# A change to a kernel

A Trainium2 kernel in Tile. Each change is traced through the code before it is run; then its result is given, and at the end why.

## The inputs

From the reference program:

~~~python
D_MODEL = 1024
BATCH = 1
SEQ = 1024
DEPTH = 1
CHUNK = 64
Q_BLOCK = 128
MEM_LEN = 256
EPS = 1e-6
MLA_HEADS = 4
MLA_Q_RANK = 256
MLA_KV_RANK = 128
MLA_NOPE = 64
MLA_ROPE = 32
MLA_V = 128
ROPE_THETA = 10000.0
FOX_HEADS = 4
FOX_DIM = 64
CHK_HEADS = 4
CHK_DIM = 64
CHK_LEFT = 8
BAND = (CHK_LEFT + 1) * CHUNK
REL_MAX = 128
REL_SIZE = (CHUNK - 1) + REL_MAX + 1
A_WIDTH = MLA_HEADS * MLA_V
B_WIDTH = FOX_HEADS * FOX_DIM
C_WIDTH = CHK_HEADS * CHK_DIM
MIX_WIDTH = A_WIDTH + B_WIDTH + C_WIDTH
IN_SIZES = (MLA_Q_RANK, MLA_KV_RANK, MLA_ROPE,
            B_WIDTH, B_WIDTH, B_WIDTH, FOX_HEADS,
            C_WIDTH, C_WIDTH, C_WIDTH)
IN_WIDTH = sum(IN_SIZES)
IN_SPLIT_POINTS = tuple(int(v) for v in np.cumsum(IN_SIZES)[:-1])
CROSS_HEADS = 4
CROSS_DIM = 128
CROSS_WIDTH = CROSS_HEADS * CROSS_DIM
FFN_HIDDEN = ((-(-(8 * D_MODEL) // 3) + 255) // 256) * 256
DEPTH_2 = 2
N_A = DEPTH_2 // 2
N_B = DEPTH_2 - N_A
EXPAND = 2
A_WIDTH_2 = EXPAND * D_MODEL
def setup_inputs(seed=0):
    out = dict(first_inputs(seed))
    for name, value in second_inputs(seed + 1).items():
        if name != "x":
            out[name + "_2"] = value
    return out
def setup_inputs(seed=0):
    import zlib
    import numpy as np
    out = dict(_drawn_inputs(seed))
    spreads = {}
    factors = {'norm_cross': 8.0,
     'norm_mem': 8.0,
     'norm_g_2': 4.283,
     'ada_b_2': 3.867,
     'a_scale_2': 3.146,
     'kv_norm_g_2': 8.0,
     'kv_ada_b_2': 8.0,
     'b_sinks_2': 50.548,
     'rel_bias_2': 3.385}
    for name, (base, spread) in spreads.items():
        noise = np.random.default_rng([zlib.crc32(name.encode()), seed]).standard_normal(out[name].shape)
        drawn = base * np.exp(spread * noise) if base else spread * noise
        out[name] = jnp.asarray(drawn.astype(out[name].dtype))
    for name, factor in factors.items():
        out[name] = (out[name] * factor).astype(out[name].dtype)
    return out
~~~

## The kernel

This version passes the check below. Parts that the changes do not touch are left out, as marked.

~~~python
from contextlib import ExitStack, contextmanager, nullcontext
import concourse.bass as bass
import concourse.tile as tile
from concourse import mybir
from concourse._compat import with_exitstack
F32 = mybir.dt.float32
F32R = mybir.dt.float32r
BF16 = mybir.dt.bfloat16
AF = mybir.ActivationFunctionType
ALU = mybir.AluOpType
AX = mybir.AxisListType
PSUM = bass.MemoryType.PSUM
DRAM = bass.MemoryType.DRAM
S = 1024
HW = 512
# ... lines 16 to 29 left out
def run(*gens):
    for g in gens:
        for _ in g:
            pass
def chain(*gens):
    for g in gens:
        yield from g
def weave(main, fill=None, rate=0.0, bg=(), every=1, lower=nullcontext):
    credit, n = 0.0, 0
    bg = list(bg)
    for t in main:
        yield t
        credit = min(credit + t * rate, 4.0)
        while fill is not None and credit > 0:
            with lower():
                u = next(fill, DONE)
            if u is DONE:
                fill = None
                break
            if u is None:
                break
            credit -= u
            yield u
        n += 1
        if n % every == 0:
            for g in list(bg):
                try:
                    next(g)
                except StopIteration:
                    bg.remove(g)
    for g in bg:
        run(g)
# ... lines 62 to 67 left out
def mix(main, bg, every=1):
    for n, t in enumerate(main, 1):
        yield t
        if n % every == 0:
            next(bg, None)
@with_exitstack
def tile_net(ctx: ExitStack, tc: tile.TileContext, I: dict, out: bass.AP, dbg=None):
    nc = tc.nc
    V, A, G, T = nc.vector, nc.scalar, nc.gpsimd, nc.tensor
    def dump(name, ap):
        if dbg is not None and name in dbg:
            nc.sync.dma_start(out=dbg[name], in_=ap)
    cst = ctx.enter_context(tc.tile_pool(name="cst", bufs=1))
    tmpp = ctx.enter_context(tc.tile_pool(name="tmpp", bufs=3))
    smp = ctx.enter_context(tc.tile_pool(name="smp", bufs=23))
    wp = ctx.enter_context(tc.tile_pool(name="wp", bufs=3))
# ... lines 84 to 88 left out
    lane, tmps = [None], [0]
    @contextmanager
    def on(name, priority=0):
        old, lane[0] = lane[0], name
        with tc.high_priority(priority) if priority else nullcontext():
            yield
        lane[0] = old
    def tmp(name="tmp"):
        tmps[0] += 1
        second = tmps[0] % 5 in (1, 3) if lane[0] is None else lane[0] == "fill"
        return tmpp.tile([128, 528], F32, tag="tmp2" if second else "tmp", name=name, bufs=2 if second else 3)
# ... lines 100 to 102 left out
    def wide(name="wd"):
# ... lines 104 to 123 left out
    def load_w(upto):
        while wpos[0] < min(upto, len(wlist)):
            key, src, n, _ = wlist[wpos[0]]
            raw = wp.tile([128, 1024], F32, tag="wraw", name="wraw", bufs=2)
# ... lines 128 to 131 left out
    def split_w(upto):
        while wpos[1] < min(upto, len(wlist)):
            load_w(wpos[1] + 2)
            key, src, n, own = wlist[wpos[1]]
            raw = wraw.pop(key)
            if own is not None:
                wh, wl = wown[own](), wown[own]()
            else:
                wh = wp.tile([128, 1024], F32R, tag="wh", name="wh")
# ... lines 141 to 199 left out
    plan("kv_k", I["w_kv_k"])
    plan("kv_v", I["w_kv_v"])
    for t in range(8):
        plan(("q", t), I["b_w_in"][t])
        plan(("bz", t), I["b_w_in"][8 + t])
# ... lines 205 to 210 left out
        for f in range(NPART):
            plan(("bo", f, e), I["b_w_out"][f, :, 768:1024], 256)
    def split(h, l, src):
        A.activation(out=h, in_=src, func=AF.Copy)
# ... lines 215 to 222 stand in the diff
    ident = cst.tile([128, 128], F32, name="ident")
    nc.sync.dma_start(out=ident, in_=I["k_ident"])
    vec = cst.tile([128, NVEC], F32, name="vec")
    nc.sync.dma_start(out=vec, in_=I["vec"])
    ones = cst.tile([128, 128], F32, name="ones")
    V.memset(ones, 1.0)
# ... lines 229 to 231 left out
    V.tensor_copy(out=identb, in_=ident)
    ada = cst.tile([128, 64], F32, name="ada")
# ... lines 234 to 236 left out
    class Norm:
        def __init__(self, n, width=HW, eng=None, scale=None):
            self.n, self.width, self.eng, self.acc = n, width, eng or V, None
            self.scale = scale
        def add(self, a, i=0):
            kw = {} if self.scale is None else {"scale": self.scale(i)}
            if self.acc is None:
                self.acc = tmpp.tile([128, HW], F32, tag="acc", name="acc", bufs=3)[:, :self.width]
                A.activation(out=self.acc, in_=a, func=AF.Square, **kw)
                return
            sq = tmp("sq")[:, :self.width]
            A.activation(out=sq, in_=a, func=AF.Square, **kw)
            self.eng.tensor_tensor(out=self.acc, in0=self.acc, in1=sq, op=ALU.add)
        def total(self):
# ... lines 251 to 257 stand in the diff
        def per_token(self, cols, rows):
            r = rsqrt(self.total(), self.n)
            V.tensor_copy(out=cols, in_=r)
            spread(r, rows)
# ... lines 262 to 265 left out
        V.tensor_scalar(out=v, in0=ss, scalar1=1.0 / n, scalar2=eps, op0=ALU.mult, op1=ALU.add)
        return v
    def power(v):
        r = small(v.shape[-1], "nr")
        G.tensor_tensor(out=r, in0=v, in1=half[:, :v.shape[-1]], op=ALU.pow)
        return r
    def spread(r, o=None):
# ... lines 273 to 280 stand in the diff
        return o
    def apply_norm(a, r, gain, h, l, shift=None, eng=None):
        xn = tmp("xn")[:, :r.shape[-1]]
        (eng or V).tensor_tensor(out=xn, in0=a, in1=r, op=ALU.mult)
        if shift is None:
            A.activation(out=h, in_=xn, func=AF.Copy, scale=gain)
            V.scalar_tensor_tensor(out=l, in0=xn, scalar=gain, in1=h.bitcast(F32), op0=ALU.mult, op1=ALU.subtract)
        else:
            A.activation(out=xn, in_=xn, func=AF.Identity, scale=gain, bias=shift)
            split(h, l, xn)
    def g_apply(aps, r, gains, X, shifts=None, k0=0):
        for i, a in enumerate(aps):
            apply_norm(a, r, gains(i), X[0][:, k0 + i, :], X[1][:, k0 + i, :], None if shifts is None else shifts(i))
            yield 0.0
    def order(nf, tail=2):
# ... lines 296 to 298 left out
        t = list(range(max(nf - tail, 0), nf))
        return o + [(f, 0) for f in t] + [(f, 1) for f in t]
    def g_dense(wsel, seq, kt, X, evac, ps_of=None, k0=0, first=None):
        first = first or (lambda f: wsel(f)[0])
        for f, hf in seq:
            key, off = wsel(f)
            wh, wl = getw(key)
            ps = (ps_of or wide)()
            Xh, Xl = X[hf]
            for k in range(kt):
                sl = slice(off + k * 128, off + (k + 1) * 128)
                mm3(ps, wh[:, sl], wl[:, sl], Xh[:, k0 + k, :], Xl[:, k0 + k, :], k == 0, k == kt - 1)
                if k == kt - 1:
                    evac(f, hf, ps)
                if k == min(1, kt - 1):
                    ahead(first(f))
                yield 0.65
# ... lines 316 to 333 left out
    keep = keepst.enter_context(tc.tile_pool(name="keep", bufs=1))
# ... lines 335 to 344 left out
    xp = xist.enter_context(tc.tile_pool(name="xin", bufs=1))
    X = [(xp.tile([128, 8, HW], F32R, name=f"xih{hf}"), xp.tile([128, 8, HW], F32R, name=f"xil{hf}"))
# ... lines 347 to 350 left out
    def g_raw(src, n, gain, h, l, nm, cols, rows):
        w = HW // n
        for q in range(8 // n):
            t = ring.tile([128, n, w], F32, tag="ring", name="ring", bufs=RING)
            nc.sync.dma_start(out=t, in_=src(q))
            for e in range(n):
                k = q * n + e
                A.activation(out=h[:, k, :], in_=t[:, e, :], func=AF.Copy, scale=vc(gain, k))
                V.scalar_tensor_tensor(out=l[:, k, :], in0=t[:, e, :], scalar=vc(gain, k), in1=h[:, k, :].bitcast(F32),
# ... lines 360 to 365 stand in the diff
        yield from g_raw(lambda q: I["xT"][:, q:q + 1, hs(hf)], 1, "norm_mix", *X[hf], Norm(1024, eng=G),
                         rxt[:, 4 * hf:4 * hf + 4], rx[:, hs(hf)])
        V.tensor_tensor(out=rope[0:64, hs(hf)], in0=rope[0:64, hs(hf)], in1=rx[0:64, hs(hf)], op=ALU.mult)
        yield 0.0
    def evac_in(f, hf, ps):
        if f == 0:
            V.tensor_tensor(out=kpe[64:96, hs(hf)], in0=ps[0:32], in1=rope[0:32, hs(hf)], op=ALU.mult)
            t = tmp("rt")
            V.tensor_tensor(out=t[64:96, :HW], in0=ps[32:64], in1=rope[32:64, hs(hf)], op=ALU.mult)
            V.tensor_tensor(out=kpe[64:96, hs(hf)], in0=kpe[64:96, hs(hf)], in1=t[64:96, :HW], op=ALU.add)
            V.tensor_tensor(out=lf[64:68, hs(hf)], in0=ps[64:68], in1=rx[64:68, hs(hf)], op=ALU.mult)
            A.activation(out=lf[64:68, hs(hf)], in_=lf[64:68, hs(hf)], func=AF.Identity, bias=vc("f_bias")[64:68])
        elif f <= 3:
            V.tensor_tensor(out=cq[:, f - 1, hs(hf)], in0=ps, in1=rx[:, hs(hf)], op=ALU.mult)
        else:
            t = tmp("qkev")
            V.scalar_tensor_tensor(out=t[:, :HW], in0=ps, scalar=0.125 if f in (4, 5, 8, 9) else 1.0, in1=rx[:, hs(hf)],
                                   op0=ALU.mult, op1=ALU.mult)
            nc.sync.dma_start(out=d_qk[f - 4, :, hs(hf)], in_=t[:, :HW])
    def g_latent_norm():
        for hf in range(2):
            nm = Norm(256)
# ... lines 388 to 393 stand in the diff
                               (cqh[:, :, hs(hf)], cql[:, :, hs(hf)]))
            nm = Norm(128)
            nm.add(cq[:, 2, hs(hf)])
            yield 0.0
            r = nm.rstd()
# ... lines 399 to 401 left out
    def g_setup(pool):
# ... lines 403 to 410 left out
        V.tensor_copy(out=on33, in_=z33)
        V.tensor_copy(out=on33[0:1], in_=ones[0:1])
        V.tensor_copy(out=on33[32:33], in_=ones[0:1])
        yield 0.0
        ta = ya[:, 3, :]
        one4 = ones[64:68, 0:1]
        A.activation(out=ta[64:68], in_=lf[64:68], func=AF.Abs)
        yield 0.0
        V.tensor_copy(out=maskb, in_=mk)
        A.activation(out=ta[64:68], in_=ta[64:68], func=AF.Exp, scale=-1.0)
# ... lines 421 to 424 left out
        A.activation(out=ta[64:68], in_=ta[64:68], func=AF.Ln, bias=one4)
        bv = pool.tile([4, 384], F32, name="bv")
        V.tensor_copy(out=bv, in_=psb[:4, :384])
        V.tensor_scalar(out=bv, in0=bv, scalar1=psb[:4, 0:1], scalar2=None, op0=ALU.subtract)
        nc.sync.dma_start(out=d_bc, in_=bv.rearrange("h (o t) -> h o t", o=1).to_broadcast([4, 128, 384]))
        yield 0.0
        V.scalar_tensor_tensor(out=ta[64:68], in0=lf[64:68], scalar=0.0, in1=ta[64:68], op0=ALU.min, op1=ALU.subtract)
        V.tensor_scalar(out=ta[64:68], in0=ta[64:68], scalar1=-1.0, scalar2=None, op0=ALU.mult)
# ... lines 433 to 435 left out
        V.tensor_tensor_scan(out=lf[64:68], data0=one4.to_broadcast([4, S]), data1=ta[64:68], initial=0.0, op0=ALU.mult, op1=ALU.add)
# ... lines 437 to 442 left out
    def g_in_v(b):
        w = [getw(("in_v", b, 0)), getw(("in_v", b, 1))]
        for st in range(8):
            Xh, Xl = X[st // 4]
            tk = slice((st % 4) * 128, (st % 4) * 128 + 128)
            ps = wide()[:, :256]
            for k in range(8):
                wh, wl = w[k // 4]
# ... lines 451 to 464 left out
    with tc.tile_pool(name="ring", bufs=1) as ring:
# ... lines 466 to 481 left out
        run(weave(g_dense(inw, [(3, 0), (3, 1)], 8, X, evac_in), bg=[gm], every=2))
    seq = [(f, hf) for f in range(4, 12) for hf in range(2)]
    with tc.tile_pool(name="aset", bufs=1) as aset:
# ... lines 485 to 491 left out
        for i, (ps, o, bias) in enumerate(segs):
# ... lines 493 to 504 left out
        for i, (ps, o, _) in enumerate(segs):
# ... lines 506 to 511 left out
        V.reciprocal(out=sm[:, 0:1], in_=sm[:, 0:1])
# ... lines 513 to 585 left out
    def heads_attend(pool, heads, scale_of, scores, items_of, out_of, prep, late, live_max=4):
        tiles, bg = {}, [None, None]
# ... lines 588 to 592 left out
        def exps(row, st):
            segs, K, j0, nm = st
# ... lines 595 to 624 left out
        A.activation(out=t[a, :w], in_=ps[b, :w], func=AF.Copy)
        V.tensor_tensor(out=dst, in0=ps[a, :w], in1=t[a, :w], op=ALU.add)
    yb, yc = ya[:, 0:2, :], ya[:, 2:4, :]
    with tc.tile_pool(name="at", bufs=1, side="right") as at:
# ... lines 629 to 679 left out
        def mla_scores(h, b):
            (qh, ql), (kh, kl) = mq[h], mk_[h]
            K = 128 * (b + 1)
            qs = slice(b * 128, b * 128 + 128)
            segs, t = [], 0.0
            for o in range(0, K, 512):
# ... lines 686 to 689 left out
                last = o + w == K
# ... lines 691 to 715 left out
        def g_ckv():
            for f in range(8):
                wh, wl = getw(("ckv", f))
                ps = mmtile()[:, :256]
                for st in range(1 if f < 4 else 2):
                    for k in range(8):
                        sl = slice(k * 128, (k + 1) * 128)
                        if f < 4:
                            mm3(ps, wh[:, sl], wl[:, sl], mh[:, k, :], ml[:, k, :], k == 0, k == 7)
                        else:
                            tk = slice(st * 128, st * 128 + 128)
                            mm3(ps[:, tk], mh[:, k, tk], ml[:, k, tk], wh[:, sl], wl[:, sl], k == 0, k == 7)
                t = tmp("ckev")
# ... lines 729 to 731 left out
                else:
                    for st in range(2):
                        tk = slice(st * 128, st * 128 + 128)
                        A.activation(out=t[:, tk], in_=ps[:, tk], func=AF.Copy, scale=rmt[:, st:st + 1])
                    nc.sync.dma_start(out=d_cv[:, f - 4, :], in_=t[:, :256])
                yield 2.6
        def ysplit():
            return [[keep8("Y" + e, F32R).rearrange("p (a b) -> p a b", a=4) for e in "hl"] for hf in range(2)]
        def g_ynorm(src, nk, k0, Y):
            for hf in range(2):
                nm = Norm(nk * 128)
# ... lines 743 to 748 stand in the diff
        def g_wo(key, nf, kt, seq, src, dst, Y):
            t = {}
            def load(i):
                if i < len(seq):
                    f, hf = seq[i]
                    t[seq[i]] = tmpp.tile([128, HW], F32, tag="acc", name="xt", bufs=3)
# ... lines 755 to 761 left out
            yield from g_dense(lambda f: ((key, f // nf), (f % nf) * kt * 128), seq, kt, Y, evac, mmtile)
        fhf = [(f, hf) for f in range(8) for hf in range(2)]
        ops64 = {}
        def prep64(h):
# ... lines 766 to 770 left out
            vr = tmp("vr")[:, :HW].rearrange("p (t d) -> p t d", t=8)
# ... lines 772 to 796 left out
        def scores64(ps, h, qs, ks, more=()):
# ... lines 798 to 803 left out
        def fox_scores(h, b):
            K = 128 * (b + 1)
# ... lines 806 to 837 left out
        def chk_scores(h, b):
            j0 = max(0, b - 4)
            K = 128 * (b + 1 - j0)
# ... lines 841 to 871 left out
        def g_fill():
# ... lines 873 to 877 left out
            Y = ysplit()
            with tc.high_priority(-LOWER):
                run(g_ynorm(ya, 4, 0, Y))
            yield 0.2
            yield from g_wo("o_a", 2, 4, fhf, I["xT"], d_y1, Y)
            while ndone[0] < 32:
                yield None
            Y = ysplit()
            with tc.high_priority(-LOWER):
                run(g_ynorm(yb, 2, 4, Y))
            yield 0.2
            yield from g_wo("o_b", 4, 2, fhf, d_y1, d_x, Y)
# ... lines 890 to 892 left out
        lane[0] = "main"
        run(weave(heads_attend(at, range(12), lambda h: sc96 if h < 4 else 1.0,
                               lambda h, b: SCORES[h // 4](h, b), items_of, out_of, prep, start64, 5), fill, 0.5, lower=lambda: on("fill", LOWER)))
        lane[0] = None
        Y = ysplit()
        gy = g_ynorm(yc, 2, 6, Y)
        run(weave(fill, bg=[gy], every=2))
        run(gy)
    yast.close()
    fixst.close()
    lfst.close()
    xst, xres = ExitStack(), ExitStack()
    Xp = xst.enter_context(tc.tile_pool(name="Xp", bufs=2, side="right"))
    xpool = xres.enter_context(tc.tile_pool(name="xpool", bufs=1, side="right"))
    x = xpool.tile([128, 8, S], F32, name="x")
    for hf in range(2):
        for q in range(4):
            nc.sync.dma_start(out=x[:, 2 * q:2 * q + 2, hs(hf)], in_=d_x[:, 2 * q:2 * q + 2, hs(hf)])
    def Xtile():
        return (Xp.tile([128, 8, HW], F32R, tag="Xh", name="Xh"), Xp.tile([128, 8, HW], F32R, tag="Xl", name="Xl"))
    def xt(k, hf):
        return x[:, k, hs(hf)]
    class Residual:
        def __init__(self, norm=True, gate=None, eng=None, raw=None):
            self.nm = [Norm(1024, eng=eng), Norm(1024, eng=eng)] if norm else None
            self.gate, self.raw = gate, raw
        def __call__(self, f, hf, ps):
            if self.gate is None:
                V.tensor_tensor(out=xt(f, hf), in0=xt(f, hf), in1=ps, op=ALU.add)
            else:
                V.scalar_tensor_tensor(out=xt(f, hf), in0=ps, scalar=self.gate(f), in1=xt(f, hf),
                                       op0=ALU.mult, op1=ALU.add)
            if self.nm is not None:
                self.nm[hf].add(xt(f, hf), f)
            if self.raw is not None:
                self.raw(f, hf)
    def raw_split(f, hf, gains, X):
        A.activation(out=X[hf][0][:, f, :], in_=xt(f, hf), func=AF.Copy, scale=gains(f))
        V.scalar_tensor_tensor(out=X[hf][1][:, f, :], in0=xt(f, hf), scalar=gains(f),
# ... lines 932 to 936 left out
    def g_norm(nm, hf, gains, X, shifts=None):
        r = nm.rstd()
        yield 0.0
        yield from g_apply([xt(k, hf) for k in range(8)], r, gains, X, shifts)
    seqA, seqB = [(f, 0) for f in range(8)], [(f, 1) for f in range(8)]
    owc = lambda f: (("o_c", f // 4), (f % 4) * 256)
    X = [Xtile(), Xtile()]
    gn = lambda i: vc("norm_cross", i)
# ... lines 945 to 952 stand in the diff
    with tc.tile_pool(name="cr", bufs=1) as cr:
        q = [(cr.tile([128, 4, HW], F32R, name=f"cqh{hf}"), cr.tile([128, 4, HW], F32R, name=f"cql{hf}"))
             for hf in range(2)]
        sc128 = 128.0 ** -0.5
        def evac_q(f, hf, ps):
            t = tmp("qn")[:, :HW]
            V.tensor_tensor(out=t, in0=ps, in1=rq[hf], op=ALU.mult)
            split(q[hf][0][:, f, :], q[hf][1][:, f, :], t)
        cks, cvs = {}, {}
        def load_ck(h):
            t = tmp("ldk")[:, :256]
            nc.sync.dma_start(out=t, in_=d_ck[:, h, :])
            return t
        def load_cv(h):
            t = tmp("ldv")[:, :256].rearrange("p (a b) -> p a b", a=2)
            nc.sync.dma_start(out=t, in_=d_cv[:, h, :].rearrange("p (a b) -> p a b", a=2))
            return t
        def split_ck(h, t):
            cks[h] = [cr.tile([128, 256], F32R, tag=f"ck{e}", name="ck", bufs=2) for e in range(2)]
            split(*cks[h], t)
        def split_cv(h, t):
            cvs[h] = [cr.tile([128, 2, 128], F32R, tag=f"cv{e}", name="cv", bufs=2) for e in range(2)]
            split(*cvs[h], t)
        def g_cross_half(hf, Xo):
# ... lines 977 to 994 left out
            def exps(row, st):
# ... lines 996 to 1000 left out
                for e in range(2):
                    A.activation(out=pt[:, 2 * b2 + e, :], in_=ps[:, e * 256:e * 256 + 256], func=AF.Exp,
                                 bias=mx[:, e:e + 1], scale=sc128, accum_out=sm[:, e:e + 1])
# ... lines 1004 to 1019 left out
            def head(row, before):
# ... lines 1021 to 1025 left out
                elif (h, 1) not in ld and b2 == 1:
# ... lines 1027 to 1029 left out
                    if ck is not None:
# ... lines 1031 to 1034 left out
        run(g_dense(cqw, [(0, 0), (1, 0), (0, 1), (1, 1)], 8, X, evac_q, first=lambda f: ("cq", 0)))
        split_ck(0, load_ck(0))
        run(g_dense(cqw, [(2, 0), (2, 1), (3, 0)], 8, X, evac_q))
        Xo = [Xtile(), None]
        rest = g_dense(cqw, [(3, 1)], 8, X, evac_q, mmtile)
        ga = weave(g_cross_half(0, Xo[0]), rest, 1.0)
        run(ga)
        run(rest)
        Xo[1] = Xtile()
        cow = [lambda f, e=e: (("co", f // 2, e), (f % 2) * 512) for e in range(2)]
        res = Residual()
        coA = g_dense(cow[0], seqA, 4, Xo, res, mmtile)
        run(weave(g_cross_half(1, Xo[1]), coA, 0.75))
# ... lines 1048 to 1056 stand in the diff
        cact = ff.tile([128, 8], F32, name="cact", bufs=1)
        A.activation(out=cact, in_=vc("c_2", 0, 8), func=AF.Silu)
        def g_modulation(ch):
            acc = ff.tile([128, 1024], F32, tag="wide", name="aacc", bufs=6)
            raws = {}
            def load(k):
                if k < 8:
                    raws[k] = ff.tile([128, 1024], F32, tag="wide", name="araw", bufs=6)
                    nc.sync.dma_start(out=raws[k], in_=I["ada_w"][ch, k])
            load(0)
            load(1)
            yield 0.0
# ... lines 1069 to 1075 stand in the diff
                load(k + 2)
                yield 0.0
            for h in range(2):
                tp = tptile("adt")
                for j in range(4):
                    T.transpose(tp[:, j * 128:(j + 1) * 128], acc[:, (4 * h + j) * 128:(4 * h + j + 1) * 128], ident)
                yield 0.4
                V.tensor_reduce(out=ada[:, ch * 8 + h * 4:ch * 8 + h * 4 + 4],
                                in_=tp.rearrange("p (a b) -> p a b", a=4), op=ALU.add, axis=AX.X)
                yield 0.0
        def g_gu(c, H):
            for jj in range(2):
                j = 2 * c + jj
                sg = {}
                def evac_g(f, hf, ps):
                    sg[hf] = tmp("sg")[:, :HW]
# ... lines 1092 to 1094 left out
                def evac_u(f, hf, ps):
# ... lines 1096 to 1098 left out
                    split(H[0][:, jj, hf, :], H[1][:, jj, hf, :], sg[hf])
                for part in ((((0, 0),), ((0, 1),)) if c == 0 else (((0, 0), (0, 1)),)):
                    yield from g_dense(lambda f: (("gate", j), 0), part, 8, X, evac_g, wide, first=lambda f: ("gate", j))
                    yield from g_dense(lambda f: (("up", j), 0), part, 8, X, evac_u, wide,
                                       first=lambda f: ("gate" if c == 0 else "up", j))
# ... lines 1104 to 1119 left out
        mods = chain(*[g_modulation(ch) for ch in range(8)])
        Hs = []
        for c in range(NCH):
            Hs.append(Htile())
            if c == 0:
# ... lines 1125 to 1127 left out
                for hf in range(2):
                    gr = g_apply([xt(k, hf) for k in range(8)], rf[hf], gf, X[hf])
                    run(weave(take(gu, 16), bg=[gr], every=2))
                run(gu)
            else:
                run(mix(g_gu(c, Hs[c]), mods, 5))
            if 1 <= c < NCH - 1:
                run(mix(g_down(c - 1, seqA + seqB, add), mods, 3))
        run(mods)
        V.tensor_tensor(out=ada[:, 0:48], in0=ada[:, 0:48], in1=vc("ada_b_2", 0, 48), op=ALU.add)
        V.tensor_tensor(out=ada[:, 48:64], in0=ada[:, 48:64], in1=vc("kv_ada_b_2", 0, 16), op=ALU.add)
        for (so, gname, gi) in ((8, "norm_g_2", 0), (32, "norm_g_2", 8), (56, "kv_norm_g_2", 0)):
            V.scalar_tensor_tensor(out=ada[:, so:so + 8], in0=ada[:, so:so + 8], scalar=1.0, in1=vc(gname, gi, 8),
                                   op0=ALU.add, op1=ALU.mult)
        sums = [(Norm(1024), Norm(1024, eng=G, scale=lambda i: vc("final_norm", i))) for _ in range(2)]
        gg = smp.tile([128, 8], F32, tag="gg", name="gg", bufs=1)
        V.tensor_tensor(out=gg, in0=vc("final_norm", 0, 8), in1=ada[:, 8:16], op=ALU.mult)
        def add_sums(f, hf, ps):
            add(f, hf, ps)
# ... lines 1147 to 1152 stand in the diff
            x5.append(power(v[0]))
            yield 0.0
            yield from g_apply([xt(k, hf) for k in range(8)], r2, lambda i: gg[:, i:i + 1], Xo,
                               lambda i: ada[:, i:i + 1])
        def g_x5(hf, x5):
            r1 = spread(x5[hf])
            yield 0.0
            for k in range(8):
                V.scalar_tensor_tensor(out=xt(k, hf), in0=xt(k, hf), scalar=vc("final_norm", k), in1=r1,
# ... lines 1162 to 1164 left out
        X, x5 = [Xtile(), None], []
        run(weave(g_down(9, seqB, add_sums, 2), bg=[g_two_norms(0, X[0], x5)]))
        X[1] = Xtile()
    dump("x3", x)
    with tc.tile_pool(name="pl", bufs=1) as pl:
# ... lines 1170 to 1174 left out
        def evac_u(win, f, hf, ps):
            u = tmp("u")
# ... lines 1177 to 1197 left out
            split(Ph[:, f, hs(hf)], Pl[:, f, hs(hf)], u[:, 16:528])
        sz = {}
        def evac_z(f, hf, ps):
            sz[f, hf] = pl.tile([128, HW], F32, tag="sz", name="sz", bufs=4)
            A.activation(out=sz[f, hf], in_=ps, func=AF.Silu)
        def g_group(g, s, e, halves, Y):
            wh, wl = getw(("grp", g * 2 + s, e))
            for hf in halves:
                for jj in range(2):
                    py = wide()
                    for k in range(4):
                        sl = slice((jj * 4 + k) * 128, (jj * 4 + k + 1) * 128)
                        mm3(py, wh[:, sl], wl[:, sl], Ph[:, k, hs(hf)], Pl[:, k, hs(hf)], k == 0, k == 3)
                    z = sz.pop((jj, hf))
                    V.scalar_tensor_tensor(out=z, in0=py, scalar=vc("a_scale_2", g * 4 + s * 2 + jj), in1=z,
                                           op0=ALU.mult, op1=ALU.mult)
                    split(Y[0][:, jj, hf, :], Y[1][:, jj, hf, :], z)
                    ahead(("grp", g * 2 + s, e))
                    yield 2.6
        def g_aout(g, s, e, seq, Y, evac):
            w = [getw(("aout", g * 4 + s * 2 + jj, e)) for jj in range(2)]
            for f, hf in seq:
                sl = slice(f * 128, (f + 1) * 128)
                ps = wide()
                for jj in range(2):
                    mm3(ps, w[jj][0][:, sl], w[jj][1][:, sl], Y[0][:, jj, hf, :], Y[1][:, jj, hf, :], jj == 0, jj == 1)
                evac(f, hf, ps)
# ... lines 1225 to 1230 stand in the diff
            if g == 0:
                useq = [(0, 0), (1, 0), (0, 1), (1, 1)] + useq[4:]
            gu = g_dense(lambda f: (("u", g * 4 + f), 0), useq, 8, X, lambda f, hf, ps: evac_u(win, f, hf, ps), wide,
                         first=(lambda f: ("u", 0 if f < 2 else f)) if g == 0 else None)
            if g == 0:
                run(mix(gu, chain(g_two_norms(1, X[1], x5), g_x5(0, x5), g_x5(1, x5)), 1))
# ... lines 1237 to 1239 left out
            for s in range(2):
                last = (g, s) == (3, 1)
                Y = [pl.tile([128, 2, 2, HW], F32R, tag=f"Y{e}", name="Y") for e in "hl"]
                for e, halves in enumerate(((0,), (1,)) if last else ((0, 1),)):
# ... lines 1244 to 1264 stand in the diff
    k1 = [kv.tile([128, S], F32R, name=f"k1{i}") for i in range(2)]
    k2 = kv.tile([128, S], F32R, name="k2")
    vv = kv.tile([128, 8, 2, 128], F32R, name="vv")
    snk = kv.tile([128, 16], F32, name="snk")
    nc.sync.dma_start(out=snk, in_=I["b_sinks_2"].to_broadcast([128, 16]))
    with tc.tile_pool(name="sset", bufs=1) as sset:
# ... lines 1271 to 1276 left out
        def evac_k(f, hf, ps):
# ... lines 1278 to 1284 left out
        def evac_v(f, hf, ps):
            vt[hf] = tmp("vt")[:, :HW]
            A.activation(out=vt[hf], in_=ps, func=AF.Copy)
        def v_tokens(hf):
            tp = tptile("vtp")
            v = vt.pop(hf)
            for j in range(4):
                T.transpose(tp[:, j * 128:(j + 1) * 128], v[:, j * 128:(j + 1) * 128], ident)
            t4 = slice(4 * hf, 4 * hf + 4)
# ... lines 1294 to 1325 stand in the diff
        def evac_sq(t, hf, ps):
            hi, lo = hl(t)
            q1 = [sw.tile([128, HW], F32R, tag="q1", name="q1", bufs=7) for _ in range(2)]
            qs_[t, hf] = q1
            for e in range(2):
                r = slice(64 * e, 64 * e + 64)
                A.activation(out=q1[e][hi], in_=ps[r], func=AF.Copy, scale=0.125)
                V.scalar_tensor_tensor(out=q1[e][lo], in0=ps[r], scalar=0.125, in1=q1[e][hi].bitcast(F32),
                                       op0=ALU.mult, op1=ALU.subtract)
        def evac_sz(t, hf, ps):
            zs_[t, hf] = tmpp.tile([128, HW], F32, tag="acc", name="zs", bufs=3)
            A.activation(out=zs_[t, hf], in_=ps, func=AF.Tanh, scale=0.5)
            V.scalar_tensor_tensor(out=zs_[t, hf], in0=zs_[t, hf], scalar=1.0, in1=ps, op0=ALU.add, op1=ALU.mult)
# ... lines 1339 to 1348 stand in the diff
                bsts[t] = sw.tile([128, 2, 256], F32, tag="bst", name="bst", bufs=2)
                nc.sync.dma_start(out=bsts[t], in_=bass.AP(
                    tensor=d_bs.tensor, offset=d_bs.offset + 2 * t * 128 * 384 + 127,
                    ap=[[383, 128], [128 * 384, 2], [1, 256]]))
        def s_scores(row):
            t, b = row
            kvh = t // 4
            hi, lo = hl(t)
# ... lines 1357 to 1359 left out
            K = 128 * (b + 1 - k0)
            ps = sctile()
            for e in range(2):
                o = ps[:, e * 256:e * 256 + K]
                T.matmul(o, lhsT=q1[e][:, qs], rhs=k1[kvh][:, k0 * 128:k0 * 128 + K], start=True, stop=False)
                T.matmul(o, lhsT=q1[e][hi, qs], rhs=k2[hi, k0 * 128:k0 * 128 + K], start=False, stop=True)
# ... lines 1366 to 1368 left out
        def s_max(row, handle):
            t, b = row
            psv, K = handle
            mx, nm, es = small(2, "mx"), small(2, "nm"), small(2, "es")
            sk = snk[:, 2 * t:2 * t + 2]
            for e in range(2):
                V.tensor_tensor_reduce(out=psv[:, e, :], in0=psv[:, e, :], in1=bsts[t][:, e, 256 - K:256], scale=1.0,
# ... lines 1376 to 1379 left out
        def s_exp(row, st):
            psv, K, nm, es = st
# ... lines 1382 to 1432 left out
        gate = Residual(norm=False, gate=lambda f: ada[:, 40 + f:41 + f])
        def g_load_o(ks):
            todo = [(hf, k) for hf in range(2) for k in ks]
            ld = {}
            for i in range(len(todo) + 2):
# ... lines 1438 to 1441 left out
                if i >= 2:
                    hf, k = todo[i - 2]
                    split(Yx[hf][0][:, k, :], Yx[hf][1][:, k, :], ld.pop(i - 2))
                    yield 0.6
        def g_final_fill():
            yield from g_load_o(range(6))
            yield from g_dense(lambda f: (("bo", f, 2), 0), [(f, hf) for f in range(NPART) for hf in range(2)], 6, Yx, gate, two)
            yield from g_load_o(range(6, 7))
        def g_stream():
            for t in range(1, 8):
                while cur[0] < t - 1:
                    yield None
                for u in g_qz(t):
# ... lines 1455 to 1458 left out
            Yx.extend([Xtile(), Xtile()])
            yield from g_final_fill()
        cur, ready = [0], [0]
        def s_head(row, before):
            t, b = row
            if before and b == 0 and (cur[0] < t or t == 0):
                cur[0] = t
                while ready[0] < t:
                    next(stream)
# ... lines 1468 to 1474 stand in the diff
        run(stream)
        gate = Residual(gate=lambda f: ada[:, 40 + f:41 + f])
        def g_out(hf):
# ... lines 1478 to 1483 stand in the diff
                t = tmp("fo")[:, :HW]
                V.scalar_tensor_tensor(out=t, in0=xt(k, hf), scalar=vc("final_g_2", k), in1=r, op0=ALU.mult, op1=ALU.mult)
                nc.sync.dma_start(out=out[:, k, hs(hf)], in_=t)
                yield 0.0
        run(g_out(0))
        run(mix(g_out(1), g_fin(0), 4))
        run(g_fin(1))
    xres.close()
    xst.close()
def _layout(inp):
# ... lines 1494 to 1497 left out
    def ft(w, kt=None):
        K, F = w.shape
# ... lines 1500 to 1502 left out
    def col(v):
        return v.reshape(-1, 128).T
    x, mem = a["x"][0], a["mem"][0]
    r["xT"] = x.T.reshape(8, 128, S).transpose(1, 0, 2)
    r["memT"] = mem.T.reshape(8, 128, 256).transpose(1, 0, 2)
    w = a["w_in"][0]
    cuts = np.cumsum([256, 128, 32, 256, 256, 256, 4, 256, 256])
    wq, wkv, wkr, fq, fk, fv, wf, cqw, ckw, cvw = np.split(w, cuts, axis=1)
# ... lines 1511 to 1577 left out
def kernel(**inputs):
# ... lines 1579 to 1583 left out
    for name, a in _layout(inputs).items():
        arrays[f"in_{name}"] = a
        aps[name] = nc.dram_tensor(f"in_{name}", a.shape, F32, kind="ExternalInput").ap()
# ... lines 1587 to 1591 left out
~~~

## The check

Each version is built for the chip and then run in the instruction-level simulator with its race detector on. The run must end, and the outputs must be finite and agree with the reference within bounds. A version can fail by a data race, a semaphore race, a deadlock, NaN or inf, wrong values, a read of memory that it has not written, or a refusal by the build. The simulator fills memory that was never written with NaN and refuses most reads of bytes that still belong to an earlier tile. Tile gives a tile its slot at its first write; tiles of one tag take their slots in the order in which the code first writes them, while other ready work may be reordered; a deadlock over slots is found when the kernel is built.

## Change 1, to the kernel above

~~~diff
--- before.py
+++ after.py
@@ -215,8 +215,21 @@
         V.tensor_tensor(out=l, in0=src, in1=h.bitcast(F32), op=ALU.subtract)
     def gcopy(out, src):
         G.tensor_scalar(out=out, in0=src.bitcast(F32), scalar1=1.0, scalar2=1.0, op0=ALU.mult, op1=ALU.mult)
+    pins = []
+    slack = [99, 99]
+    P_IN = P_LAT = P_Y = P_QA = P_QB = P_FA = P_FB = P_TA = P_TB = P_KA = P_KB = P_OA = P_OB = 99, 99
+    P_Y, P_TA, P_TB = (5, 7), (6, 12), (6, 12)
+    def pin(ins, n):
+        if lane[0] is None and n < 99:
+            pins.append([n, ins.ins])
     def mm3(ps, wh, wl, xh, xl, start, stop):
-        T.matmul(ps, lhsT=wh, rhs=xh, start=start, stop=False)
+        ins = T.matmul(ps, lhsT=wh, rhs=xh, start=start, stop=False)
+        for p in list(pins):
+            p[0] -= 1
+            if p[0] < 0:
+                pins.remove(p)
+                tc.add_manual_dep(ins.ins, p[1].name, mybir.DependencyInfo(
+                    mybir.DependencyClass.NoSync, mybir.DependencyReason.DATA), reason="pin")
         T.matmul(ps, lhsT=wl, rhs=xh, start=False, stop=False)
         T.matmul(ps, lhsT=wh, rhs=xl, start=False, stop=stop)
     A.preload_act_table_set("natural_log_exp_and_others")
@@ -251,7 +264,8 @@
             n = self.width // 128
             ps = (mmtile if lane[0] == "fill" else tptile)("ssq")[:, :n]
             for j in range(n):
-                T.matmul(ps[:, j:j + 1], lhsT=self.acc[:, j * 128:(j + 1) * 128], rhs=ones[:, 0:1], start=True, stop=True)
+                ins = T.matmul(ps[:, j:j + 1], lhsT=self.acc[:, j * 128:(j + 1) * 128], rhs=ones[:, 0:1], start=True, stop=True)
+            pin(ins, slack[0])
             return ps
         def rstd(self):
             return spread(rsqrt(self.total(), self.n))
@@ -273,8 +287,9 @@
         w = r.shape[-1] * 128
         ps = (mmtile if lane[0] == "fill" else tptile)("spr")[:, :w]
         for j in range(r.shape[-1]):
-            T.matmul(ps[:, j * 128:(j + 1) * 128], lhsT=r[:, j:j + 1].to_broadcast([128, 128]), rhs=ident,
-                     start=True, stop=True)
+            ins = T.matmul(ps[:, j * 128:(j + 1) * 128], lhsT=r[:, j:j + 1].to_broadcast([128, 128]), rhs=ident,
+                           start=True, stop=True)
+        pin(ins, slack[1])
         if o is None:
             o = tmpp.tile([128, HW], F32, tag="rs", name="rs", bufs=2)[:, :w]
         A.activation(out=o, in_=ps, func=AF.Copy)
@@ -360,6 +375,7 @@
                                        op0=ALU.mult, op1=ALU.subtract)
                 nm.add(t[:, e, :])
             yield 0.0
+        slack[:] = P_IN
         nm.per_token(cols, rows)
         yield 0.0
     def g_x(hf):
@@ -388,6 +404,7 @@
             for k in range(2):
                 nm.add(cq[:, k, hs(hf)])
             yield 0.0
+            slack[:] = P_LAT
             r = nm.rstd()
             yield 0.0
             yield from g_apply([cq[:, k, hs(hf)] for k in range(2)], r, lambda i: vc("q_norm", i),
@@ -743,6 +760,7 @@
                 for k in range(nk):
                     nm.add(src[:, k, hs(hf)])
                     yield 0.0
+                slack[:] = P_Y
                 r = nm.rstd()
                 yield 0.0
                 yield from g_apply([src[:, k, hs(hf)] for k in range(nk)], r, lambda i: vc("out_norm", k0 + i), Y[hf])
@@ -945,8 +963,10 @@
     res, rq = Residual(eng=G, raw=lambda f, hf: raw_split(f, hf, gn, X)), []
     oc0 = lambda f: ("o_c", 0)
     run(g_dense(owc, seqA, 2, Y, res, wide, first=oc0))
+    slack[:] = P_QA
     rq.append(res.nm[0].rstd())
     run(g_dense(owc, seqB, 2, Y, res, wide, first=oc0))
+    slack[:] = P_QB
     rq.append(res.nm[1].rstd())
     keepst.close()
     dump("x1", x)
@@ -1048,9 +1068,11 @@
         run(coA)
         X = [Xtile(), None]
         gf = lambda i: vc("norm_ffn", i)
+        slack[:] = P_FA
         rf = [res.nm[0].rstd(), None]
         run(weave(g_dense(cow[1], seqB, 4, Xo, res), bg=[g_raw_split(0, gf, X)], every=4))
         X[1] = Xtile()
+        slack[:] = P_FB
         rf[1] = res.nm[1].rstd()
     dump("x2", x)
     with tc.tile_pool(name="ff", bufs=2) as ff:
@@ -1069,7 +1091,8 @@
             for k in range(8):
                 raw = raws.pop(k)
                 if k == 0:
-                    V.tensor_scalar(out=acc, in0=raw, scalar1=cact[:, 0:1], scalar2=None, op0=ALU.mult)
+                    tc.keep_in_program_order(
+                        V.tensor_scalar(out=acc, in0=raw, scalar1=cact[:, 0:1], scalar2=None, op0=ALU.mult))
                 else:
                     V.scalar_tensor_tensor(out=acc, in0=raw, scalar=cact[:, k:k + 1], in1=acc,
                                            op0=ALU.mult, op1=ALU.add)
@@ -1147,6 +1170,7 @@
             for nm in sums[hf]:
                 nm.add(xt(f, hf), f)
         def g_two_norms(hf, Xo, x5):
+            slack[:] = P_TB if hf else P_TA
             v = [mean(nm.total(), 1024, e) for nm, e in zip(sums[hf], (EPS, 0.0))]
             V.scalar_tensor_tensor(out=v[1], in0=v[0], scalar=EPS, in1=v[1], op0=ALU.mult, op1=ALU.add)
             r2 = spread(power(v[1]))
@@ -1225,6 +1249,16 @@
                 ahead(("aout", g * 4 + s * 2, e))
                 yield 1.3
         gate = Residual(norm=False, gate=lambda f: ada[:, 16 + f:17 + f])
+        def g_two_inputs(hf, r, outs):
+            for k in range(8):
+                xn = tmp("xr")[:, :HW]
+                V.tensor_tensor(out=xn, in0=xt(k, hf), in1=r[hf], op=ALU.mult)
+                for Xo, go, so in outs:
+                    xs = tmp("xs")[:, :HW]
+                    A.activation(out=xs, in_=xn, func=AF.Identity, scale=ada[:, go + k:go + k + 1],
+                                 bias=ada[:, so + k:so + k + 1])
+                    split(Xo[0][:, k, :], Xo[1][:, k, :], xs)
+                    yield 0.0
         for g in range(4):
             win = 2 << g
             useq = [(f, hf) for f in range(4) for hf in range(2)]
@@ -1244,21 +1278,16 @@
                     if last:
                         rg = Residual(gate=lambda f: ada[:, 16 + f:17 + f]) if e == 0 else rg
                     zseq = [(jj, hf) for jj in range(2) for hf in halves]
-                    gz = chain(
-                        g_dense(lambda f: (("z", g * 4 + s * 2 + f, e), 0), zseq, 8, X, evac_z, wide),
-                        g_group(g, s, e, halves, Y),
-                        g_aout(g, s, e, [(f, hf) for hf in halves for f in range(8)], Y, rg if last else gate))
+                    gz = g_dense(lambda f: (("z", g * 4 + s * 2 + f, e), 0), zseq, 8, X, evac_z, wide)
+                    gy = chain(g_group(g, s, e, halves, Y),
+                               g_aout(g, s, e, [(f, hf) for hf in halves for f in range(8)], Y, rg if last else gate))
                     if last and e == 1:
-                        XA = Xtile()
-                        r = [None, None]
-                        def g_kvnorm(hf, Xo):
-                            r[hf] = rg.nm[hf].rstd()
-                            yield 0.0
-                            yield from g_apply([xt(k, hf) for k in range(8)], r[hf], lambda i: ada[:, 56 + i:57 + i], Xo,
-                                               lambda i: ada[:, 48 + i:49 + i])
-                        run(mix(gz, g_kvnorm(0, XA), 2))
+                        r = [rg.nm[0].rstd(), None]
+                        run(gz)
+                        XA, XL = Xtile(), Xtile()
+                        run(mix(gy, g_two_inputs(0, r, ((XA, 56, 48), (XL, 32, 24))), 1))
                     else:
-                        run(gz)
+                        run(gz, gy)
     dump("x6", x)
     pool_split[0] = True
     kv = ctx.enter_context(tc.tile_pool(name="kv", bufs=1))
@@ -1294,32 +1323,19 @@
             src = tp.rearrange("p (t h d) -> p t h d", t=4, h=2)
             A.activation(out=vv[:, t4, :, 0:64], in_=src, func=AF.Copy)
             V.tensor_tensor(out=vv[:, t4, :, 64:128], in0=src, in1=vv[:, t4, :, 0:64].bitcast(F32), op=ALU.subtract)
-        XB = Xtile()
-        X = [XA, XB]
+        r[1] = rg.nm[1].rstd()
         kw = lambda f: ("kv_k", 0)
         vw = lambda f: ("kv_v", 0)
         kw0 = lambda f: "kv_k"
         psb = optile("psb")
         T.matmul(psb[:16, :384], lhsT=rbs, rhs=ohs, start=True, stop=True)
-        gB = g_kvnorm(1, XB)
-        next(gB)
-        kva = chain(g_dense(kw, [(0, 0)], 8, X, evac_k, first=kw0), g_dense(vw, [(0, 0)], 8, X, evac_v, first=kw0))
-        run(mix(kva, gB, 1))
-        run(gB)
+        X = [XA, None]
+        run(g_dense(kw, [(0, 0)], 8, X, evac_k, first=kw0), g_dense(vw, [(0, 0)], 8, X, evac_v, first=kw0))
         bv = sset.tile([16, 384], F32, name="bv")
         V.tensor_tensor(out=bv, in0=psb[:16, :384], in1=mks, op=ALU.add)
         nc.sync.dma_start(out=d_bs, in_=bv.rearrange("h (o t) -> h o t", o=1).to_broadcast([16, 128, 384]))
-        XA = Xtile()
-        gl = lambda hf, Xo: g_apply([xt(k, hf) for k in range(8)], r[hf], lambda i: ada[:, 32 + i:33 + i], Xo,
-                                    lambda i: ada[:, 24 + i:25 + i])
-        glA = gl(0, XA)
-        kvb = chain(g_dense(kw, [(0, 1)], 8, X, evac_k, first=kw0), g_dense(vw, [(0, 1)], 8, X, evac_v, first=kw0))
-        run(mix(kvb, glA, 1))
-        run(glA)
-        v_tokens(0)
-        v_tokens(1)
         XB = Xtile()
-        X = [XA, XB]
+        X = [XL, XB]
     with tc.tile_pool(name="sw", bufs=1) as sw:
         qs_, zs_ = {}, {}
         hl = lambda t: (slice(64, 128), slice(0, 64)) if t >= 4 else (slice(0, 64), slice(64, 128))
@@ -1339,10 +1355,14 @@
         def two():
             turn[0] += 1
             return mmtile() if turn[0] % 2 else sctile()
+        def g_q(t, hf, first=None):
+            return g_dense(lambda f: (("q", t), 0), [(t, hf)], 8, X, evac_sq, two, first=lambda f: first or ("q", t))
+        def g_z(t, hf):
+            return g_dense(lambda f: (("bz", t), 0), [(t, hf)], 8, X, evac_sz, two, first=lambda f: ("q", t))
         def g_qz(t):
             for hf in range(2):
-                yield from g_dense(lambda f: (("q", t), 0), [(t, hf)], 8, X, evac_sq, two, first=lambda f: ("q", t))
-                yield from g_dense(lambda f: (("bz", t), 0), [(t, hf)], 8, X, evac_sz, two, first=lambda f: ("q", t))
+                yield from g_q(t, hf)
+                yield from g_z(t, hf)
         bsts = {}
         def bst_load(t):
             if t < 8:
@@ -1468,7 +1488,16 @@
                 bst_load(t + 1)
         stream = g_stream()
         bst_load(0)
-        run(mix(g_qz(0), gl(1, XB), 1))
+        gB = g_two_inputs(1, r, ((XB, 56, 48),))
+        run(mix(g_q(0, 0, "kv_k"), gB, 1))
+        run(gB)
+        run(g_dense(kw, [(0, 1)], 8, X, evac_k, first=kw0), g_dense(vw, [(0, 1)], 8, X, evac_v, first=kw0))
+        XB = Xtile()
+        X[1] = XB
+        run(mix(g_z(0, 0), g_two_inputs(1, r, ((XB, 32, 24),)), 1))
+        v_tokens(0)
+        v_tokens(1)
+        run(g_q(0, 1), g_z(0, 1))
         run(weave(g_attend(sw, [(t, b) for t in range(8) for b in range(8)], s_scores, s_max, s_exp, s_norm, s_items, 4,
                            s_head),
                   stream, 2.0))
@@ -1478,6 +1507,7 @@
             yield from g_dense(lambda f: (("bo", f, hf), 0), [(f, hf) for f in range(NPART, 8)], 8, Yx, gate, wide)
             yield from g_dense(lambda f: (("bo", f, hf), 0), [(f, hf) for f in range(NPART)], 2, Yx, gate, wide, 6)
         def g_fin(hf):
+            slack[:] = P_OB if hf else P_OA
             r = gate.nm[hf].rstd()
             yield 0.0
             for k in range(8):
~~~

### Trace

1. Hunks in order.
- `pins`, `slack`, `pin`, `mm3`: a NoSync edge between a later `mm3` first matmul and a recorded matmul; TensorE only.
- `total`, `spread`: record the last matmul; PSUM tiles "ssq", "spr" unchanged.
- `slack[:] =` lines: only `P_Y` (5,7), `P_TA`, `P_TB` (6,12) are below 99.
- `g_modulation`: the k=0 `tensor_scalar` goes inside `tc.keep_in_program_order`; tag "wide".
- `g_two_inputs`: new; tags "tmp", "tmp2", reads `r[hf]` (tag "rs", bufs 2), `ada` columns.
- Last pool group: `gz`/`gy` split; `XA, XL` from tags "Xh"/"Xl" (pool `Xp`, bufs 2).
- `sset` block: `r[1]` taken early, only half 0 of k/v computed, `X = [XL, XB]`.
- `g_q`, `g_z` split out of `g_qz`.
- Start of `sw`: half 1 of k/v, two `XB` fills, `v_tokens` moved; `getw` key order changes.

2. Pins: is the edge a cycle? `pin` records only when `lane[0] is None`. `g_fill` runs with lane "fill" in the weave; `gy = g_ynorm(yc, 2, 6, Y)` runs after `lane[0] = None`, so it pins with 5 and 7. The call is `add_manual_dep(ins.ins, p[1].name, ...)`. If it makes the pinned matmul precede the later `mm3`, it follows program order and, slots apart, cannot cycle. If it makes the pinned matmul wait for the `mm3`, that `mm3` must not need the norm. In `g_two_norms(0)`, woven with `g_down(9, seqB, ..., 2)`, "ssq" waits 7 `mm3` calls and the spread 13; seqB has 8 groups of 4, 32 calls, none reading `X[0]`. The spread is traced on the first background step, so 13 fits.

3. `g_two_norms(1)` under `mix(gu, ..., 1)`: useq starts (0,0),(1,0), 16 calls on `X[0]`, then (0,1) reads `X[1]`. The spread is traced after call 1, so its partner is call 14, still half 0. `g_x5(0)` spreads after about 10 more steps, partner near call 24; it feeds only `x`, which these matmuls do not read. For `gy` in `weave(fill, bg=[gy], every=2)`: partners are `g_wo("o_b")` calls on the earlier `Y`. How many of these remain depends on lines left out, among them 873-877 and 890-892. If fewer than 8 remain for hf=0, the partner would be an `o_c` call that reads the new `Y[0]`: a possible cycle under the second reading. Also `ysplit()` takes its tiles "Yh"/"Yl" from `keep8`, left out, where their tag and bufs stand.

4. Stale `slack`: it stays (6,12) from `g_two_norms(1)` until `g_fin`, because `P_KA`, `P_KB` are never assigned. So `rg.nm[0].rstd()` and `rg.nm[1].rstd()` are pinned. `rg.nm[0].rstd()` is followed by `run(gz)` for e=1: zseq (0,1),(1,1), 16 calls on `X[1]`. Partners are calls 7 and 13, independent of `r[0]`. `rg.nm[1].rstd()` is followed by k and v on `XA`, 16 calls; partners 7 and 13 read `XA`, written from `r[0]`. Both fit inside 16 calls.

5. Slots of "Xh"/"Xl", two each. In the pool section `X[0]`, `X[1]` hold both. `X[0]` is last read by `gz` at e=0, `X[1]` by `gz` at e=1. `run(gz)` now ends before `g_two_inputs(0, ...)` writes: k=0 writes `XA[..][:,0,:]` (slot of `X[0]`), then `XL` (slot of `X[1]`). Both releases depend on TensorE work traced earlier. `gy` reads `Ph`, `Pl`, `Y`, not `X`. This holds.

6. Does `mix(gy, g_two_inputs, 1)` finish the background? `mix` does not drain. `g_two_inputs` yields 8×2 = 16 times, writing before each yield. `gy` at e=1: `g_group` yields 2; `g_aout` has 8 pairs. Line 1224 `evac(f, hf, ps)` is followed by `ahead(("aout", g * 4 + s * 2, e))` and `yield 1.3`, one yield per pair: 8. Total 10 yields, so `next(bg)` runs 10 times.

7. Correction check on step 6: is there a second yield inside the `jj` loop? The printed loop holds only `mm3(ps, w[jj][0][:, sl], ...)`; lines 1224 and 1225 are adjacent, so none is hidden. `g_group` with `halves = (1,)` has `for jj in range(2)` with one `yield 2.6`. `chain` adds nothing. The count of 10 stands.

8. Running the ten steps: step 1 writes `XA` k=0, step 2 `XL` k=0, step 5 `XA` k=2, step 6 `XL` k=2, step 9 `XA` k=4, step 10 `XL` k=4. Then `mix` ends with `main`. The generator is created inline, `g_two_inputs(0, r, ((XA, 56, 48), (XL, 32, 24)))`, has no name, and no later `run` reaches it. Slices k=5,6,7 of `XA[0]`, `XA[1]`, `XL[0]`, `XL[1]` get no writer. For comparison the removed form had `gz` chained: 16+2+8 = 26 yields at `every=2`, 13 steps against the 9 needed by `g_kvnorm`.

9. First reader: `X = [XA, None]` then `g_dense(kw, [(0, 0)], 8, X, evac_k, first=kw0)`. With kt=8 it issues `mm3(..., Xh[:, k0 + k, :], Xl[:, k0 + k, :], ...)` for k=0..7. At k=5 the matmul reads `XA[0][:, 5, :]`, bytes 10240..12287 of the partition row of the slot. Those bytes were last written under the earlier tile `X[0]`. The simulator refuses most reads of bytes that still belong to an earlier tile. `g_q(0, 0)` would meet the same on `XL`.

10. Remaining places. Second phase slots: `XA` released after k,v half 0; `XB` (kv) takes its slot; `run(gB)` drains its 8 steps. The second `XB` needs the first `XB` released after k,v half 1, traced before it; `XL` stays live. `mix(g_z(0, 0), g_two_inputs(1, ...), 1)`: 8 yields against 8 steps, each writing before its yield, so k=7 is written. "rs" holds `r[0]`, `r[1]`: two of two. `vt[0]` lives in a "tmp"/"tmp2" slot across many `tmp()` calls until `v_tokens(0)`, which now comes after `gB`, `vt[1]` and a second fill. Calls rotate 3 in 5 to "tmp" (3 slots), 2 in 5 to "tmp2" (2 slots). If both `vt` tiles fall on "tmp2", later "tmp2" tiles wait for `v_tokens`, which needs only `vt` and a `tptile`, so the scheduler can issue it early; slots come from a free pool. With one held, `xn` and `xs` still rotate. No cycle is shown. The weight order (`getw` of ("q",0) before the second use of "kv_k") rests on lines 141-199, left out; `first="kv_k"` for `g_q(0,0)` keeps `ahead` anchored there, but "wh" with bufs 3 then holds kv_k, kv_v and q0 at once, and any prefetch beyond is decided in unseen lines. `keep_in_program_order` wraps one unchanged VectorE instruction with SBUF operands; its behaviour is not printed.

11. Weighing. The unwritten k=5..7 slices follow from printed counts, 10 against 16, on every schedule. Build-time faults would come earlier: a pin cycle (step 3), a slot deadlock on "wh" or "tmp" (step 10), or an error in `getw`; each is possible only and depends on unseen lines. The forecast is that the build completes and the kv_k matmul at k=5 is refused for reading bytes of the earlier `X[0]` tile.

Verdict before the run: it reads memory that it has not written, or goes out of bounds (chance of passing: 3 in 100).

### Result

The version read memory that it had not written, or went out of bounds.

~~~text
RuntimeError: Attempt to read data for sbuf tensor Xh_16810 (id: 2001) accessed memory that's potentially conflicting with
  - Xh_12570 (line 930, id: 1604)
~~~

## Trying a fix

Steps 6 to 9 found it: `Xh_16810` (id 2001), refused in the read, is likely step 9's `XA`, and `Xh_12570` (line 930, id 1604) the slot's earlier tile. A repair must run the six steps that remain after `gy`; draining them there completes both `XA` and `XL`.

~~~diff
--- before.py
+++ after.py
@@ -1286,5 +1286,7 @@
                         run(gz)
                         XA, XL = Xtile(), Xtile()
-                        run(mix(gy, g_two_inputs(0, r, ((XA, 56, 48), (XL, 32, 24))), 1))
+                        gA = g_two_inputs(0, r, ((XA, 56, 48), (XL, 32, 24)))
+                        run(mix(gy, gA, 1))
+                        run(gA)
                     else:
                         run(gz, gy)
~~~

After the ten mixed steps, `run(gA)` supplies the other six, so slices 5 to 7 of `XA` and `XL` are written before any reader. No new tile stays live and no `mm3` count moves. The later fill under `g_z(0, 0)` has 8 steps against 8 yields and needs nothing. The risk is a fault hidden so far: `vt[0]` held in a rotating slot, or `evac_k`, left out, used after `sset` closes. The build already completed with that order, which makes these less likely. Chance of passing: 88 in 100.

The patched version passed the check.

The run confirms that finishing the background after `gy` removes the refused read and that the check finds no second fault behind it; the patched version was not run on a chip. The patch cures the fault and gives up no part of the change: the ten mixed steps stay, and six are traced after `gy`. The forecast's worry over `evac_k` was a guess, since its body is left out. No other printed place needs mending.

## Why change 1 failed

`mix` calls `next(bg, None)` once per `every` yields of `main` and never drains `bg`. A background generator is therefore complete only if its steps fit into those calls or later code, such as a `run`, takes the rest. The rule comes from the code of `mix` and from the check, under which most reads of bytes of an earlier tile are refused.

Before the change, `mix(gz, g_kvnorm(0, XA), 2)` was protected by its count alone: 26 yields gave 13 steps for the 9 needed.

A chip would be harmed (not run): by the code, three of eight contraction slices for half 0 would hold stale data.

The trace in hindsight. Steps 6 to 8 decided it.

Step 4, "`P_KA`, `P_KB` are never assigned": both are set to `99, 99`; no printed line copies them into `slack`. Step 10, "`run(gB)` drains its 8 steps": the 8 yields of `g_q(0, 0, "kv_k")` under `mix` already take all 8 steps, so `run(gB)` finds no write left.

Step 2's count of calls rested on the left-out `g_down`; steps 3 and 10 on left-out fill and weight lines; step 9's `X[0]` slot is likely, not named by the message.

The build completed, so the pin cycle, the slot deadlock and the `getw` error did not occur. The patched version keeps the pins and the late `v_tokens`, and it passed.

To carry over. When a change regroups the generators given to `mix`, count the yields of `main` divided by `every` against the steps the background needs, and look for later code, such as a `run`, that finishes it. A background generator created inline under `mix` cannot be finished afterwards.
